# A change to a kernel

A Trainium2 kernel in raw Bass. Each change is traced through the code before it is run; then its result is given, and at the end why.

## The inputs

From the reference program:

~~~python
D_MODEL = 1024
BATCH = 1
SEQ = 512
DEPTH = 1
CTX_LEN = 256
GRID_W = 64
NA_HEADS = 8
HEAD_DIM = 64
NA_WIDTH = NA_HEADS * HEAD_DIM
NA_WIN_ROWS = 8
NA_WIN_COLS = 16
GM_GROUPS = 8
GM_CHUNK = 128
GM_WIDTH = D_MODEL // 2
GM_GROUP_DIM = GM_WIDTH // GM_GROUPS
PEER_HEADS = 8
PEER_N_KEYS = 128
PEER_EXPERTS = PEER_N_KEYS * PEER_N_KEYS
PEER_TOPK = 16
PEER_QDIM = 256
PEER_HALF = PEER_QDIM // 2
PEER_BLOCK = 128
ADA_CHUNKS = 6
EPS = 1e-6
NEG_INF = -1e30
IN_SPLITS = (NA_WIDTH, 2 * NA_WIDTH, 3 * NA_WIDTH, 3 * NA_WIDTH + GM_WIDTH,
             3 * NA_WIDTH + 2 * GM_WIDTH, 3 * NA_WIDTH + 2 * GM_WIDTH + D_MODEL)
IN_COLS = 3 * NA_WIDTH + 2 * GM_WIDTH + 2 * D_MODEL
ATT_HEADS = 8
ATT_KV_HEADS = 2
ATT_HEAD_DIM = 64
ATT_GROUP = ATT_HEADS // ATT_KV_HEADS
WINDOW = 128
ATT_BLOCK = 128
RET_HEADS = 4
RET_KEY_DIM = 128
RET_VAL_DIM = 256
RET_CHUNK = 128
D_FF = -(-8 * D_MODEL // (3 * 256)) * 256
ATT_Q_W = ATT_HEADS * ATT_HEAD_DIM
D_IN = sum(IN_WIDTHS)
def setup_inputs(seed=0):
    out = dict(first_inputs(seed))
    for name, value in second_inputs(seed + 1).items():
        if name != "x":
            out[name + "_2"] = value
    return out
def setup_inputs(seed=0):
    import zlib
    import numpy as np
    out = dict(_drawn_inputs(seed))
    spreads = {}
    factors = {'ctx': 4.958,
     'c_ctx': 3.24,
     'ada_b': 2.836,
     'norm1_g': 8.0,
     'norm2_g': 41.071,
     'na_rpb': 36.061,
     'gm_ln_g': 23.683,
     'gm_bs': 8.0,
     'final_g': 4.511,
     'norm_mix_2': 3.615,
     'att_sinks_2': 64.0,
     'ret_gn_gain_2': 8.0,
     'norm_ffn_2': 12.054,
     'final_norm_2': 8.012}
    for name, (base, spread) in spreads.items():
        noise = np.random.default_rng([zlib.crc32(name.encode()), seed]).standard_normal(out[name].shape)
        drawn = base * np.exp(spread * noise) if base else spread * noise
        out[name] = __import__('jax').numpy.asarray(drawn.astype(out[name].dtype))
    for name, factor in factors.items():
        out[name] = (out[name] * factor).astype(out[name].dtype)
    return out
~~~

## The kernel

This version passes the check below. Parts that the changes do not touch are left out, as marked.

~~~python
import math
from contextlib import ExitStack
import concourse.bass as bass
from concourse import mybir
F32 = mybir.dt.float32
FR = mybir.dt.float32r
U32 = mybir.dt.uint32
BF = mybir.dt.bfloat16
U16 = mybir.dt.uint16
ALU = mybir.AluOpType
ACT = mybir.ActivationFunctionType
AX_X = mybir.AxisListType.X
P = 128
D = 1024
KB = D // P
S = 512
TB = S // P
CTX = 256
R = 4
# ... lines 20 to 22 left out
NH = 8
SCALE = HD ** -0.5
# ... lines 25 to 29 left out
G0 = {}
NT = 0
for _name, _n in PARTS:
    G0[_name] = NT
# ... lines 34 to 36 left out
COLS = {}
# ... lines 38 to 43 left out
TD = TB - 1
FT = 16
FS = P // FT
SD = TD * P - FT
STEPS = SD // 4
ORDER = (TD, TD - 1, *range(TD - 1))
LEAD_IT = 9
GATE_IT = LEAD_IT + 1
# ... lines 52 to 66 stand in the diff
CONST0 = 48
MASKED = -3e38
class Tally:
# ... lines 70 to 76 left out
    def enter(self, reg, per):
        self.reg, self.per, self.first = reg, per, self.n
    def leave(self, times):
        assert self.n - self.first == self.per, (self.n - self.first, self.per)
        self.n, self.reg = self.first + self.per * times, None
# ... lines 82 to 86 left out
def build(nc, A, out):
    with ExitStack() as ctx:
        def sem(name):
            return ctx.enter_context(nc.semaphore(name))
        def allocator(stack):
            def tile(name, shape, dt=F32):
                big = 4 * math.prod(shape[1:]) >= 2048
                return stack.enter_context(nc.sbuf_tensor(name, shape, dt, align_bytes=1024 if big else 32))
            return tile
# ... lines 96 to 99 left out
        gsc = sb("gsc", [P, 3, KB])
        ident = sb("ident", [P, P])
        ones = sb("ones", [P, P])
        iota = sb("iota", [P, P])
        eps = sb("eps", [P, 1])
        eps2 = sb("eps2", [P, 1])
        fcol = sb("fcol", [P, 2, KB])
        rc = sb("rc", [P, TB])
# ... lines 108 to 111 left out
        rms, rstd = rr[:, 0, :], rr[:, 1, :]
        sc_row = rr[:, :, :].rearrange("p a b -> p (a b)")
        wraw = sb("wraw", [P, R, KB, P])
        whi = sb("whi", [P, R, KB, P], FR)
        wlo = sb("wlo", [P, R, KB, P], FR)
        X = sb("X", [P, KB, S])
        HH = sb("HH", [P, KB, S], FR)
        HL = sb("HL", [P, KB, S], FR)
        T = sb("T", [P, KB, S])
        m1 = ExitStack()
        a1 = allocator(m1)
        s2 = ExitStack()
        ada1 = allocator(s2)("ada1", [P, 16, D])
        s2.close()
        s2 = ExitStack()
# ... lines 127 to 133 left out
        s2 = ExitStack()
# ... lines 135 to 160 left out
        s2 = ExitStack()
        a2 = allocator(s2)
        SG = a2("SG", [P, 16, S])
# ... lines 164 to 169 left out
        GV = T[:, 4:8, :]
# ... lines 171 to 173 left out
        a1 = allocator(m1)
# ... lines 175 to 184 left out
        few_gates = a1("few_gates", [P, FT])
        few_wexp = a1("few_wexp", [P, FT])
        few_pick = a1("few_pick", [P, FT])
        s2 = ExitStack()
        a2 = allocator(s2)
        last = a2("last", [P, 2, NH, 16])
# ... lines 191 to 196 left out
        s2.close()
        s2 = ExitStack()
        a2 = allocator(s2)
        OI = a2("OI", [P, 8, P], FR)
# ... lines 201 to 207 stand in the diff
        SC = GS[:, 1, :, :].rearrange("p a b -> p (a b)").rearrange("p (b n k) -> p b n k", b=TB, n=16)
        keysT = T[:, 0:4, :].rearrange("p a b -> p (a b)").rearrange("p (n k) -> p n k", k=P)
        cand = T[:, 0:4, :].rearrange("p a b -> p (a b)").rearrange("p (h a b) -> p h a b", h=NH, a=16)
        small = T[:, 4:6, :].rearrange("p a b -> p (a b)").rearrange("p (t n a) -> p t n a", t=TB, n=16)
        tki = T[:, 6:8, :].rearrange("p a b -> p (a b)").bitcast(U32).rearrange("p (t n a) -> p t n a", t=TB, n=16)
        OJ = T[:, 0:4, :].rearrange("p q (t j) -> p q t j", j=P)
# ... lines 214 to 226 stand in the diff
        YFEW = T[:, 0:2, :].rearrange("p a b -> p (a b)")
        UROW = X[:, :, :].rearrange("p a b -> p (a b)").rearrange("p (n c) -> p n c", c=D)
        m1 = ExitStack()
        a1 = allocator(m1)
        ATH = a1("ATH", [P, 4, S], FR)
        ATL = a1("ATL", [P, 4, S], FR)
        OT = a1("OT", [P, 8, S])
        s2 = ExitStack()
        a2 = allocator(s2)
# ... lines 236 to 238 left out
        RV = a2("RV", [P, 4, D])
# ... lines 240 to 251 left out
        AE = flat[:, 0:1024].rearrange("p (b h k) -> p b h k", b=2, h=2)
# ... lines 253 to 256 left out
        s2 = ExitStack()
# ... lines 258 to 269 left out
        a1 = allocator(hid)
# ... lines 271 to 273 left out
        low_banks = ctx.enter_context(nc.psum_tensor("bank", [P, 4, S], F32))
        bank = [low_banks[:, b, :] for b in range(4)]
        x_row = low_banks[:, 2:4, :].rearrange("p b s -> p (b s)")
        pair = [ctx.enter_context(nc.psum_tensor(f"pair{b}", [P, 2, S], F32)) for b in range(2)]
# ... lines 278 to 284 left out
        act_dram = nc.dram_tensor("act_dram", (P, P, SD), F32).ap()
# ... lines 286 to 292 left out
        dot_act = sem("dot_act")
        row_added = sem("row_added")
        w_known = sem("w_known")
        w_hi = sem("w_hi")
        w_lo = sem("w_lo")
        tile_done = sem("tile_done")
        tile_evac = sem("tile_evac")
        ring_in = [sem(f"ring_in{s}") for s in range(R)]
        ada1_in = [sem(f"ada1_in{a}" + ("_or_gates" if a < 2 else "_or_few" if a < 6 else "")) for a in range(8)]
        gates_in = ada1_in[0:2]
        few_out, few_in, few_gate_out, few_gate_in = ada1_in[2:6]
        ada_used = sem("ada_used")
# ... lines 305 to 312 stand in the diff
        const2_in = sem("const2_in")
        n_eps = sem("n_eps")
        r_pv = sem("r_pv")
# ... lines 316 to 330 left out
        st_sum = sem("st_sum")
        st_root = sem("st_root")
# ... lines 333 to 399 left out
        g_out = [sem(f"g_out{b}") for b in range(2)]
        act_out = [sem(f"act_out{b}") for b in range(2)]
        pw = sem("pw")
        pw_hi = sem("pw_hi")
# ... lines 404 to 432 left out
        def bc(ap, axis, n):
            dims = [list(x) for x in ap.ap]
            dims.insert(axis, [0, n])
            return bass.AP(tensor=ap.tensor, offset=ap.offset, ap=dims)
# ... lines 437 to 455 left out
        def kept(j):
            return kept0[:, j - KEPT, :] if j < KEPT_GATES else kept1[:, j - KEPT_GATES, :]
# ... lines 458 to 461 left out
        def _(sp):
# ... lines 463 to 468 left out
            sp.dma_start(X[:, 0:4, :], A["x"][:, 0:4, :]).then_inc(x_in, 16)
# ... lines 470 to 482 left out
            def load_ada(a, slot):
# ... lines 484 to 487 left out
                sp.dma_start(adaw[:, slot, :], A["ada"][a - 16, :, :]).then_inc(ring_in[slot], 16)
# ... lines 489 to 515 left out
            sp.wait_ge(tile_evac, G0["wq"])
            sp.dma_start(x_dram[:, :, :], X[:, :, :]).then_inc(x_moved, 16)
# ... lines 518 to 526 left out
            def few_gates_over():
                sp.wait_ge(tk_gate, 1)
                sp.dma_start(few_gate_dram[:, :], gsel[few_tokens, TD - 1, :]).then_inc(few_gate_out, 16)
                sp.wait_ge(few_gate_out, 48)
                sp.dma_start(few_gates[:, :], few_gate_dram.rearrange("t (s f) -> (t s) f", f=FT)).then_inc(few_gate_in, 16)
            def store_g(b, part):
                sp.wait_ge(g_evac, min(b * 32 + 32, 2 * STEPS))
                sp.dma_start(gate_dram[8 * part:8 * part + 8, :, b, :].rearrange("g i c -> i g c"),
                             GS[:, b % 2, 32 * part:32 * part + 32, :].rearrange("p (g u) t -> p g (u t)", u=4))\
                    .then_inc(g_out[b % 2], 16)
            stored_at = [min(-(-16 * (b + 1) * GATE_TILES // STEPS), GATE_TILES) + 6 for b in range(2 * TD)]
            for n in range(GATE_TILES + TAIL):
# ... lines 539 to 541 left out
                for b in range(2 * TD):
                    if 0 <= n - stored_at[b] < 4:
                        store_g(b, n - stored_at[b])
# ... lines 545 to 551 stand in the diff
                sp.wait_ge(g_out[b], 64 * TD)
            for u in range(R):
                sp.wait_ge(act_out[u % 2], 16 * (u // 2 + 1))
# ... lines 555 to 560 left out
            for b in range(2):
                sp.wait_ge(act_out[b], 16 * KEPT // 2)
            def load_v(i, half, gates=True, stored=True):
                for u in range(R):
                    load_w(i * 4 + (G0["V"] + 4 + u), u)
                    if stored:
                        load_ag(i * 4 + (4 + u), u)
                if gates:
                    sp.wait_ge(pw_lo, i * 4 + 4)
                    load_gates(i + 2, half)
# ... lines 571 to 580 stand in the diff
                for u in range(4):
                    load_w(i * 4 + (G0["aq"] + u), u)
            sp.wait_ge(tile_evac, evac_before(G0["down"]))
            sp.dma_start(sc_row, bass.AP(tensor=A["fin"].tensor, offset=0, ap=[[0, P], [1, D]])).then_inc(fin_in, 16)
# ... lines 585 to 590 left out
        def _(pool):
            def lo(g, slot):
                pool.wait_ge(w_hi, g + 1)
                nc.gpsimd.tensor_tensor(wlo[:, slot, :, :].rearrange("p k c -> p (k c)"),
                                        wraw[:, slot, :, :].rearrange("p k c -> p (k c)"),
                                        whi[:, slot, :, :].rearrange("p k c -> p (k c)").bitcast(F32),
                                        ALU.subtract).then_inc(w_lo, 1)
# ... lines 598 to 608 left out
            def bias(pair):
                pool.dma_start(NB[:, pair % 2, :, :, :].rearrange("p h t k -> p (h t k)"), A["nab"][pair, :, :])\
                    .then_inc(bias_in[pair % 2], 16)
# ... lines 612 to 614 left out
            pool.dma_start(sc_row, bass.AP(tensor=A["c"].tensor, offset=0, ap=[[0, P], [1, D]])).then_inc(c2_in, 16)
# ... lines 616 to 618 left out
            for pair in range(2, 4):
                pool.wait_ge(na_add, 8 * (pair - 1))
# ... lines 621 to 643 left out
            def offsets_j(q):
                if q >= 4:
                    pool.wait_ge(og_ready, q - 3)
                nc.gpsimd.tensor_tensor(OJ[:, q % 4, :, :], bc(iota[:, :], 1, 4), bc(JTS[:, q * 4:q * 4 + 4], 2, P),
                                        ALU.subtract).then_inc(oj_ready, 1)
# ... lines 649 to 702 left out
        def _(act):
# ... lines 704 to 728 left out
            def root(b, dst, bias):
                nc.scalar.activation(dst, bank[b][:, :], ACT.Sqrt, bias=bias[:, 0:1], scale=1.0 / D).then_inc(st_root, 1)
# ... lines 731 to 752 left out
            def ada_rows(turn, c):
                act.wait_ge(ada_done, turn + 1)
                nc.scalar.activation(mrow[:, c, :], bank[7 - c // 2 * 2][:, :], ACT.Copy).then_inc(ada_row, 1)
# ... lines 756 to 773 left out
            for kb in range(KB):
                for ordered, tokens in ((HP, HH), (LP, HL)):
                    nc.scalar.activation(ordered[:, kb, :].rearrange("p (b r c) -> p r b c", b=TB, r=8),
                                         by_block(tokens[:, kb, :].bitcast(F32)), ACT.Copy).then_inc(v_blocks, 1)
# ... lines 778 to 782 left out
            def na_probs(n):
                for hh in range(2):
# ... lines 785 to 787 left out
                    nc.scalar.activation(E[:, n % 2, hh, :], bank[6 - 2 * (n % 2) + hh][:, :], ACT.Exp,
                                         bias=nmx[:, n % 3, hh:hh + 1], accum_out=nsum[:, n, hh:hh + 1])\
                        .then_inc(na_exp, 1)
            def na_evac(n):
                for hh in range(2):
# ... lines 793 to 795 left out
                    nc.scalar.activation(PT[:, n % 2, hh, :], bank[hh][:, :], ACT.Copy).then_inc(na_pt, 1)
            def na_high(m):
                act.wait_ge(na_y, m + 1)
                for dst, src in zip(by_token(YAH[:, m, :]), by_tile(Y[:, m, :, :].rearrange("p t q -> p (t q)"))):
                    ins = nc.scalar.activation(dst, src, ACT.Copy)
                ins.then_inc(na_hi, 1)
            na_probs(0)
            for b in range(TB):
# ... lines 804 to 807 left out
                nc.scalar.activation(VV[:, b, :], bank[b][:, :], ACT.Copy).then_inc(tile_evac, 1)
# ... lines 809 to 814 left out
            for u in range(4):
# ... lines 816 to 819 left out
                nc.scalar.activation(UT[:, u, :], bank[u][:, :], ACT.Gelu_apprx_tanh).then_inc(tile_evac, 1)
# ... lines 821 to 823 left out
            for b in (3, 2, 1, 0):
                nc.scalar.activation(GV[:, b, :], bank[4 + b][:, :], ACT.Gelu_apprx_tanh).then_inc(tile_evac, 1)
            act.wait_ge(gm_var, 4)
            nc.scalar.activation(st[:, 8:12], st[:, 4:8], ACT.Sqrt, bias=eps[:, 0:1]).then_inc(gm_root, 1)
# ... lines 828 to 833 left out
            for b in range(4):
                act.wait_ge(gm_y, b + 1)
                nc.scalar.activation(YBH[:, b, :], MX[:, b, :], ACT.Copy).then_inc(gm_hi, 1)
            for u in range(8):
                ahead(G0["pa"], u)
                if u >= 4:
                    for k in range(2):
                        kb = 2 * (u - 4) + k
                        act.wait_ge(mg_m, kb + 1)
                        nc.scalar.activation(HH[:, kb, :], T[:, kb, :], ACT.Copy).then_inc(mg_hi, 1)
# ... lines 844 to 849 left out
                    act.wait_ge(tile_evac, G0["out"] + u)
                    square(u - 1)
# ... lines 852 to 858 stand in the diff
                nc.scalar.activation(SC[:, :, n, :], bank[4 + n % 4].rearrange("p (b k) -> p b k", b=TB), ACT.Copy)\
                    .then_inc(sc_evac, 1)
            for n in range(16):
                ahead(G0["wq"], n)
                tile_ready(G0["wq"] + n)
                nc.scalar.activation(QP[:, n, :], bank[n % R], ACT.Copy).then_inc(tile_evac, 1)
# ... lines 865 to 869 left out
            for b in range(2):
                ins = nc.scalar.activation(sc_row[:, b * S:(b + 1) * S], x_row[:, b * S:(b + 1) * S], ACT.Copy)
            ins.then_inc(sc_evac, 1)
            for part, tokens in enumerate((HH, HL)):
                ins = nc.scalar.activation(few_tok[:, part, :, :].rearrange("p k (t s) -> p k t s", s=FS),
                                           bc(tokens[:, :, SD:TD * P].bitcast(F32), 3, FS), ACT.Copy)
            ins.then_inc(sc_evac, 1)
            def act_tile(j, u, evac_turns=None):
                tile_ready(j + G0["U"])
                if evac_turns is not None:
                    act.wait_ge(act_out[u % 2], evac_turns)
                nc.scalar.activation(actb[:, u % 2, :], bank[u % 2][:, 0:SD], ACT.Gelu_apprx_tanh).then_inc(tile_evac, 1)
                act.wait_ge(tile_evac, j + (G0["U"] + 1))
                act.dma_start(act_dram[j, :, :], actb[:, u % 2, :]).then_inc(act_out[u % 2], 16)
# ... lines 884 to 900 left out
            nc.scalar.activation(few_x, pair[0][:, :, :].rearrange("p b s -> p (b s)"), ACT.Copy).then_inc(sc_evac, 1)
# ... lines 902 to 905 left out
            def gate_high(h, stored=None):
                act.wait_ge(g_done, h + 1)
                if stored is not None:
                    act.wait_ge(g_out[h // 32 % 2], stored)
                t = 2 * (h % 32)
                high = bank[4 + h % 3].rearrange("p (t w j) -> p w j t", t=2, w=2)[:, 0]
                nc.scalar.activation(GS[:, h // 32 % 2, :, t:t + 2], high, ACT.Copy).then_inc(g_high, 1)
# ... lines 913 to 915 left out
            ahead(G0["U"], 4 * GATE_IT)
            for n in range(STEPS + 2):
# ... lines 918 to 920 left out
                for u in range(units(n) // 8, units(n + 1) // 8):
                    gate_tile(u)
                    if u < GATE_TILES - 1:
                        ahead(G0["U"], 4 * GATE_IT + u + 1)
            with act.Fori(GATE_IT + GATE_TILES // 4, KEPT // 4) as i:
                u_iteration(i)
            def act_kept(j):
# ... lines 928 to 940 stand in the diff
                    pw_tile(u - 1, u - 1)
                act_kept(124 + u)
            def dots_act(a, b):
                act.wait_ge(dot_done, b + FT)
                if a == 0:
                    nc.scalar.activation(acts[:, P:DOTS], dots[:, P:DOTS], ACT.Gelu_apprx_tanh)
                nc.scalar.activation(acts[:, a:b], dots[:, a:b], ACT.Gelu_apprx_tanh).then_inc(dot_act, 1)
            def v_tiles(i):
                for u in range(4):
                    ahead(G0["V"], u, i)
                    pw_tile(i * 4 + (u + 3), (u + 3) % R)
            dots_act(0, ACTS[0])
            with act.Fori(0, 12) as i:
                v_tiles(i)
            dots_act(ACTS[0], ACTS[1])
# ... lines 956 to 963 stand in the diff
            ahead(G0["V"] + 124, 1)
            ahead(G0["V"] + 124, 2)
            act.wait_ge(f_cols, 1)
            for kb in range(KB):
                act.wait_ge(res_done, kb + 1)
                nc.scalar.activation(HH[:, kb, :], X[:, kb, :], ACT.Identity, scale=fcol[:, 0, kb:kb + 1])\
# ... lines 970 to 975 left out
            act.wait_ge(st_sum, 1 + 1)
            root(7, rms, eps2)
# ... lines 978 to 981 left out
            def rv_rows(h):
# ... lines 983 to 985 left out
                for b in range(TB):
                    for i in range(2):
                        n = 2 * h + i
                        ins = nc.scalar.activation(RV[:, b, n * 256:(n + 1) * 256], bank[4 * h + b][:, i * 256:(i + 1) * 256],
                                                   ACT.Identity, scale=rc[:, b:b + 1], accum_out=rsum[:, b, n:n + 1])
                ins.then_inc(rv_raw, 1)
# ... lines 992 to 998 left out
            def at2_exp(n):
# ... lines 1000 to 1003 left out
                for hh in range(2):
                    ins = nc.scalar.activation(AE[:, n % 2, hh, k0:256], pair[n % 2][:, hh, k0:256], ACT.Exp,
                                               bias=ams[:, 0, n, hh:hh + 1], accum_out=ams[:, 1, n, hh:hh + 1])
                ins.then_inc(at_exp, 1)
            def at2_turned(n):
# ... lines 1009 to 1012 left out
                nc.scalar.activation(APT[:, n % 2, :, k0:256], pair[n % 2][:, :, 256 + k0:512], ACT.Copy).then_inc(at_pt, 1)
# ... lines 1014 to 1017 left out
            def ret_out(h):
                act.wait_ge(r_pv, 4 * h + 4)
                for vb in range(2):
                    ins = nc.scalar.activation(OT[:, 2 * h + vb, :], bank[2 + vb][:, :], ACT.Copy)
                ins.then_inc(r_oc, 1)
# ... lines 1023 to 1025 left out
            def at2_high(t):
                act.wait_ge(at_rows, t + 1)
                nc.scalar.activation(ATH[:, t, :], bank[t % 2][:, :], ACT.Copy).then_inc(at_hi, 1)
# ... lines 1029 to 1050 left out
            for k in range(8):
# ... lines 1052 to 1055 left out
                if k:
                    act.wait_ge(rg_mul, k)
                    nc.scalar.activation(RH[:, k - 1, :], T[:, k - 1, :], ACT.Copy).then_inc(rg_hi, 1)
            act.wait_ge(rg_mul, 8)
            nc.scalar.activation(RH[:, 7, :], T[:, 7, :], ACT.Copy).then_inc(rg_hi, 1)
# ... lines 1061 to 1075 left out
            for k in range(9):
                if k < 8:
                    ahead(G0["out2"], k)
                if k:
# ... lines 1080 to 1083 left out
                    nc.scalar.activation(HH[:, k - 1, :], X[:, k - 1, :], ACT.Identity,
                                         scale=col("ffn2", k - 1)).then_inc(raw_hi, 1)
# ... lines 1086 to 1112 left out
            def fin_scale(tb):
                act.wait_ge(fin_gain, tb + 1)
                act.wait_ge(fin_inv, tb + 1)
                nc.scalar.activation(four(T[:, 2 * tb + 1, :]), token_block(2 * tb + 1), ACT.Identity,
                                     scale=fin[:, 3, tb:tb + 1]).then_inc(fin_odd, 1)
            for tb in range(TB):
                fin_square(2 * tb)
                act.wait_ge(fin_sq, 3 * tb + 1)
                nc.scalar.activation(fin[:, 2, tb:tb + 1], fin[:, 0, tb:tb + 1], ACT.Identity, bias=eps[:, 0:1],
                                     scale=1.0 / D).then_inc(fin_sq, 1)
# ... lines 1123 to 1126 left out
                nc.scalar.activation(fin[:, 0, tb:tb + 1], fin[:, 1, tb:tb + 1], ACT.Sqrt, bias=fin[:, 2, tb:tb + 1],
                                     scale=1.0 / D).then_inc(fin_root, 1)
            fin_scale(TB - 1)
        @block.tensor
        def _(pe):
# ... lines 1132 to 1170 left out
            def sum_up(b, a, rows_, first=True, last=True):
                return pe.matmul(bank[b][:, :], rows_, a, start=first, stop=last)
            def norm_sum(width, added):
                pe.wait_ge(n_acc, added)
                pe.matmul(bank[4][:, 0:width], ones[:, :], T[:, 0, 0:width], start=True, stop=True).then_inc(n_sum, 1)
            def ada_half(c, half):
                pe.wait_ge(ada1_in[2 * c + half], 32)
                for p in (2 * half, 2 * half + 1):
                    for j in range(2):
                        r = 64 * (p % 2) + 32 * j
                        mm = pe.matmul(bank[7 - c // 2 * 2][r:r + 32, :], cpad[:, 2 * p + j, :],
                                       ada1[:, 4 * c + p, j * S:(j + 1) * S], start=(half == 0), stop=(half == 1))
                if half:
                    mm.then_inc(ada_done, 1)
# ... lines 1185 to 1187 left out
            def ada_turn(turn, c):
                pe.wait_ge(ada_row, turn + 1)
                a0, a1 = COLS["pick"]
# ... lines 1191 to 1193 left out
                mm.then_inc(ada_col, 1)
            def warm(n):
                pe.wait_ge(w_hi, 1)
                for _ in range(n):
                    pe.matmul(bank[2][:, :], whi[:, 0, 0, :], whi[:, 0, 0:4, :].rearrange("p k c -> p (k c)"), start=True, stop=True)
            def queries(tiles, half, blocks=range(4)):
                for kb in range(4 * half + blocks[0], 4 * half + blocks[-1] + 1):
                    pe.wait_ge(n_lo, kb + 1)
                    done = [three(bank[u][:, :], whi[:, u, kb, :], wlo[:, u, kb, :], HH[:, kb, :], HL[:, kb, :], kb == 0,
# ... lines 1203 to 1205 left out
                        mm.then_inc(tile_done, 1)
            pe.wait_ge(silu_c, 1)
            ada_half(0, 0)
# ... lines 1209 to 1221 stand in the diff
            pe.wait_ge(w_lo, G0["q"] + 3)
            queries((2,), 0)
            ada_turn(2, 1)
# ... lines 1225 to 1343 left out
            def layer(name, split, e0=0, xh=HH, xl=HL):
# ... lines 1345 to 1347 left out
                if COUNT[name] > 4:
                    with pe.Fori(1, COUNT[name] // 4) as i:
                        for u in range(4):
# ... lines 1351 to 1360 stand in the diff
                pe.wait_ge(tile_evac, G0["wq"] + n + 1)
                if n >= 4:
# ... lines 1363 to 1367 left out
            for n in range(2, 16):
                g = G0["wq"] + n
# ... lines 1370 to 1373 left out
            for kb in range(KB):
                for part, first in ((HH, True), (HL, False)):
                    mm = pe.matmul(x_row[:, kb * P:(kb + 1) * P], part[:, kb, TD * P:S].bitcast(F32), ident[:, :],
                                   start=first, stop=not first)
            mm.then_inc(sc_done, 1)
            def u_blocks(g, slot, kbs):
                for kb in kbs:
# ... lines 1381 to 1383 left out
                    mm = three(bank[slot % 2][:, 0:SD], whi[:, slot, kb, :], wlo[:, slot, kb, :], HH[:, kb, 0:SD],
                               HL[:, kb, 0:SD], kb == 0, kb == KB - 1)
                    if kb == KB - 1:
# ... lines 1387 to 1393 stand in the diff
                for part in range(2):
# ... lines 1395 to 1400 stand in the diff
            for u in range(3):
                u_tile(G0["U"] + 4 * LEAD_IT + u, u)
            pe.wait_ge(tk_gate, 1)
            pe.wait_ge(sc_evac, 19)
            for tb in range(TD):
                pe.transpose(bank[6][:, tb * P:(tb + 1) * P], gsel[:, tb, :], ident[:, :])
                pe.transpose(bank[4][:, tb * P:(tb + 1) * P], seli[:, tb, :], ident[:, :])
                mm = pe.transpose(bank[5][:, tb * P:(tb + 1) * P], selj[:, tb, :], ident[:, :])
            mm.then_inc(gt_turned, 1)
            u_tile(G0["U"] + 4 * LEAD_IT + 3, 3)
# ... lines 1411 to 1451 left out
            pe.wait_ge(row_added, V_ROWS.index(DOTS - 1) + 1)
# ... lines 1453 to 1458 left out
            pe.wait_ge(row_added, DOTS)
# ... lines 1460 to 1489 left out
            sum_up(7, SUMA, EPSONES, first=False).then_inc(st_sum, 1)
# ... lines 1491 to 1669 left out
        def _(v):
            chain = Tally()
            def then(ins):
                ins.then_inc(dve, 1)
                chain.add()
                v.wait_ge(dve, chain.at())
# ... lines 1676 to 1692 left out
            def reciprocal(dst, src, roots):
                v.wait_ge(st_root, roots)
                then(nc.vector.reciprocal(dst, src))
            def add_square(k, squared, added):
                v.wait_ge(st_sq, squared + k + 1)
                if k > 1:
                    v.wait_ge(st_acc, added + k - 1)
                nc.vector.tensor_tensor(T[:, 0, :], T[:, 0, :], T[:, k, :], ALU.add).then_inc(st_acc, 1)
# ... lines 1701 to 1753 left out
            def query_tile(u):
                v.wait_ge(tile_done, G0["q"] + u + 1)
                for dst, src in zip(by_tile(QT[:, u, :, :].rearrange("p t q -> p (t q)")), by_token(bank[u][:, :])):
                    ins = nc.vector.tensor_scalar(dst, src, SCALE, None, ALU.mult)
# ... lines 1758 to 1795 left out
            def na_low(m):
                v.wait_ge(na_hi, m + 1)
                for dst, src, high in zip(by_token(YAL[:, m, :]), by_tile(na_rows_of(m)), by_token(YAH[:, m, :])):
                    ins = nc.vector.tensor_tensor(dst, src, high.bitcast(F32), ALU.subtract)
                ins.then_inc(na_lo, 1)
# ... lines 1801 to 1805 left out
            nc.vector.reciprocal(ninv[:, :, :], nsum[:, :, :]).then_inc(na_inv, 1)
# ... lines 1807 to 1813 left out
            def ada_rows(a0, a1):
                for a in range(a0, a1):
                    v.wait_ge(ring_in[a % R], 16 * (a // R - 3))
# ... lines 1817 to 1819 left out
            for tb in range(TB):
                ins = nc.vector.bn_stats(bn[:, tb, :], GV[:, tb, :])
            then(ins)
            for tb in range(TB):
                ins = nc.vector.bn_aggr(st[:, 2 * tb + 16:2 * tb + 18], bn[:, tb, :])
# ... lines 1825 to 1829 left out
            for tb in range(TB):
                nc.vector.tensor_scalar(GV[:, tb, :], GV[:, tb, :], st[:, 2 * tb + 16:2 * tb + 17],
                                        st[:, 12 + tb:13 + tb], ALU.subtract, ALU.mult).then_inc(gm_vn, 1)
# ... lines 1833 to 1858 left out
            for u in range(4):
                v.wait_ge(tile_done, G0["pb"] + u + 1)
                nc.vector.tensor_tensor(SG[:, 8 + 2 * u, :], bank[u][:, :], SG[:, 8 + 2 * u, :], ALU.mult)
                ins = nc.vector.tensor_tensor(SG[:, 9 + 2 * u, :], bank[4 + u][:, :], SG[:, 9 + 2 * u, :], ALU.mult)
                ins.then_inc(tile_evac, 1)
# ... lines 1864 to 1871 left out
            def residual(ps, kb, gate):
                xk = X[:, kb, :]
                if gate is None:
                    return nc.vector.tensor_tensor(xk, ps, xk, ALU.add)
                return nc.vector.scalar_tensor_tensor(xk, ps, gate, xk, ALU.mult, ALU.add)
# ... lines 1877 to 1889 stand in the diff
            dotted = [0]
            def dot():
# ... lines 1892 to 1900 left out
            def sixteen(lists, values, indices, count, settled):
                for n in range(count):
                    ins = nc.vector.max(values(n)[:, 0:8], lists(n))
                settled(ins)
                for n in range(count):
                    ins = nc.vector.max_index(indices(n)[:, 0:8], values(n)[:, 0:8], lists(n))
                settled(ins)
                for n in range(count):
                    ins = nc.vector.match_replace(lists(n), values(n)[:, 0:8], lists(n), MASKED)
                settled(ins)
                for n in range(count):
                    ins = nc.vector.max(values(n)[:, 8:16], lists(n))
                settled(ins)
                for n in range(count):
                    ins = nc.vector.max_index(indices(n)[:, 8:16], values(n)[:, 8:16], lists(n))
# ... lines 1916 to 1920 left out
            def topk(n):
                tb = ORDER[n]
                turns = [0]
                def settled(ins):
                    ins.then_inc(dve, 1)
# ... lines 1926 to 1940 left out
                nc.vector.tensor_tensor(gsel[:, tb, :].rearrange("p (h k) -> p h k", h=NH), bv[:, :, :], bc(bv[:, :, 0], 2, 16),
                                        ALU.subtract).then_inc(tk_diff, 1)
# ... lines 1943 to 1968 left out
            nc.vector.tensor_scalar(which[:, 1, :], selj[:, TD, :], float(G0["V"] * P), None, ALU.add).then_inc(rows_known, 1)
            topk(1)
            first, second = seli[:, TD - 1, :], selj[:, TD - 1, :]
# ... lines 1972 to 1981 left out
            nc.vector.tensor_tensor(by_head, by_head, bc(hs[:, 1, :], 2, 16), ALU.mult).then_inc(tk_gate, 1)
            v.wait_ge(gt_turned, 1)
            nc.vector.tensor_copy(JTS[:, 0:SD], bank[5][:, 0:SD]).then_inc(j_rows, 1)
            nc.vector.tensor_copy(ITS[:, 0:SD], bank[4][:, 0:SD])
            then(nc.vector.tensor_copy(GHT[:, :], bank[6][:, 0:SD]))
            nc.vector.tensor_tensor(GLT[:, :], bank[6][:, 0:SD], GHT[:, :].bitcast(F32), ALU.subtract).then_inc(gt_split, 1)
            v.wait_ge(gt_split, 1)
            def window(i):
# ... lines 1990 to 1993 left out
                for w, gates in enumerate((GHT, GLT)):
                    ins = nc.vector.tensor_copy(gate_window[:, P:P + 2 * m].rearrange("p (n w t) -> p n w t", w=2, t=4)[:, :, w, :],
# ... lines 1996 to 2028 left out
            def lo(g, slot):
                v.wait_ge(w_hi, g + 1)
                nc.vector.tensor_tensor(wlo[:, slot, :, :].rearrange("p k c -> p (k c)"),
                                        wraw[:, slot, :, :].rearrange("p k c -> p (k c)"),
                                        whi[:, slot, :, :].rearrange("p k c -> p (k c)").bitcast(F32),
                                        ALU.subtract).then_inc(w_lo, 1)
            def expert_weights(i):
# ... lines 2036 to 2044 stand in the diff
                lo(G0["U"] + t, t % R)
                while dotted[0] < PSUM_DOTS + (t - U_POOL + 1) * tail_dots // (P - U_POOL):
                    dot()
            def pw_product(j, slot, peeled=False):
                if j < KEPT:
                    v.wait_ge(ring_in[slot], 128 + 16 * (j // R + 1))
                if j % 4 == 0:
# ... lines 2052 to 2067 stand in the diff
            nc.vector.tensor_tensor(fcol[:, 0, :], cols[:, a:a + KB], cols[:, b:b + KB], ALU.mult).then_inc(f_cols, 1)
            for u in range(3):
                pw_product(u, u, peeled=True)
# ... lines 2071 to 2075 left out
            v.wait_ge(dot_act, 1)
            v.wait_ge(few_gate_in, 48)
            then(nc.vector.tensor_tensor(few_wexp[:, :], acts[:, P:DOTS], few_gates[:, :], ALU.mult))
# ... lines 2079 to 2103 left out
            for kb in range(KB + 1):
# ... lines 2105 to 2107 left out
                if kb:
                    v.wait_ge(raw_hi, kb)
                    v.wait_ge(res_done, kb)
                    nc.vector.scalar_tensor_tensor(HL[:, kb - 1, :], X[:, kb - 1, :], fcol[:, 0, kb - 1:kb],
                                                   HH[:, kb - 1, :].bitcast(F32), ALU.mult, ALU.subtract).then_inc(raw_lo, 1)
# ... lines 2113 to 2125 left out
            v.wait_ge(st_root, 1 + 1)
            nc.vector.reciprocal(rstd, rms).then_inc(mx_r, 1)
# ... lines 2128 to 2138 left out
            nc.vector.tensor_copy(rc[:, :], bank[7][:, 0:TB]).then_inc(mx_rc, 1)
# ... lines 2140 to 2156 left out
            def at2_mask(n):
                t, a = n // 4, n % 4
                v.wait_ge(at_s, n + 1)
                if n == 0:
                    v.wait_ge(alibi_in, 16 * DOTS // R + 16)
# ... lines 2162 to 2239 left out
            for k in range(8):
                g = G0["ga2"] + k
                scaled_tile(g, T[:, k, :], g % R).then_inc(tile_evac, 1)
                ins = nc.vector.scalar_tensor_tensor(X[:, k, :], X[:, k, :], col("fin1", k), rms, ALU.mult, ALU.mult)
# ... lines 2244 to 2417 left out
~~~

## The check

Each version is built for the chip and then run in the instruction-level simulator with its race detector on. The run must end, and the outputs must be finite and agree with the reference within bounds. A version can fail by a data race, a semaphore race, a deadlock, NaN or inf, wrong values, a read of memory that it has not written, or a refusal by the build. The simulator fills memory that was never written with NaN and refuses most reads of bytes that still belong to an earlier tile.

## Change 1, to the kernel above

~~~diff
--- before.py
+++ after.py
@@ -52,15 +52,15 @@
 GATE_TILES = 60
 TAIL = P - 4 * GATE_IT - GATE_TILES
 U_POOL = 4 * GATE_IT + GATE_TILES + 3
-FETCH_AT = 11
+FETCH_AT = 13
 DOTS_TOP = (0, 6, 11, 11)
 TOP_DOTS = sum(DOTS_TOP)
 GATE_DOT = 3
 PSUM_DOTS = TOP_DOTS + STEPS // GATE_DOT
 U_DOTS = 96
 DOTS = P + FT
-V_DOT_TILES = [j for j in range(P) if j % 2][:DOTS - U_DOTS]
-ACTS = (60, 100, P)
+V_DOT_TILES = [9 * m // 4 + 1 for m in range(48)][:DOTS - U_DOTS]
+ACTS = (60, 100, 116, P)
 V_ROWS = [k for j in range(P) for k in ((j, P + (j + 1) // (FS - 1) - 1) if (j + 1) % (FS - 1) == 0 and (j + 1) // (FS - 1) <= FT else (j,))]
 KEPT = 112
 KEPT_GATES = 120
@@ -201,7 +201,7 @@
         OG = a2("OG", [P, 2, 2, 4, P], FR)
         s2.close()
         s2 = ExitStack()
-        kept0 = allocator(s2)("kept0", [P, KEPT_GATES - KEPT, SD])
+        kept0 = allocator(s2)("kept0", [P, KEPT_GATES - KEPT, TD * P])
         s2.close()
         m1.close()
         QP = GS[:, 0, :, :].rearrange("p a b -> p (a b)").rearrange("p (n t) -> p n t", t=S)
@@ -214,13 +214,13 @@
         ITS, JTS = T[:, 4, :], T[:, 5, :]
         m1 = ExitStack()
         a1 = allocator(m1)
-        AJ = a1("AJ", [P, R, SD])
+        AJ = a1("AJ", [P, R, TD * P])
         GJ = a1("GJ", [P, 2, 4 * TD * P])
         WH = a1("WH", [P, R, SD], FR)
         WL = a1("WL", [P, R, SD], FR)
         VROW = a1("VROW", [P, R, D])
         YROW = a1("YROW", [P, D])
-        kept1 = a1("kept1", [P, P - KEPT_GATES, SD])
+        kept1 = a1("kept1", [P, P - KEPT_GATES, TD * P])
         m1.close()
         few_x = T[:, 6:8, :].rearrange("p a b -> p (a b)")
         few_tok = T[:, 0:4, :].rearrange("p (a k) (b c) -> p a (k b) c", a=2, c=P)
@@ -305,8 +305,8 @@
         n_acc = sem("n_acc")
         ada_done = sem("ada_done")
         ada_row = sem("ada_row")
-        ada_col = sem("ada_col")
-        n_rows = sem("n_rows")
+        ada_col = sem("ada_col_or_n2_row")
+        n_rows = sem("n_rows_or_n2_inverse")
         c_in = sem("c_in")
         x_in = sem("x_in")
         const_in = sem("const_in")
@@ -545,7 +545,7 @@
             def load_ag(j, slot, peeled=False):
                 if not peeled:
                     sp.wait_ge(pw_lo, j - R + 1)
-                sp.dma_start(AJ[:, slot, :], act_dram[j, :, :]).then_inc(ring_in[slot], 16)
+                sp.dma_start(AJ[:, slot, 0:SD], act_dram[j, :, :]).then_inc(ring_in[slot], 16)
             def load_gates(g, half):
                 sp.dma_start(GJ[:, half, :], gate_dram[g, :, :, :].rearrange("i b c -> i (b c)")).then_inc(gates_in[half], 16)
             for b in range(2):
@@ -571,10 +571,11 @@
             with sp.Fori(0, 12) as i:
                 for half in range(2):
                     load_v(i * 2 + half, half)
-            load_v(24, 0)
+            for i in range(24, 28):
+                load_v(i, i % 2, stored=i + 1 < KEPT // 4)
             sp.wait_ge(dot_done, DOTS)
             sp.dma_start(X[:, :, :], x_dram[:, :, :]).then_inc(x_moved, 16)
-            for i in range(25, 31):
+            for i in range(28, 31):
                 load_v(i, i % 2, i < 30, i + 1 < KEPT // 4)
             n = (NT - G0["aq"]) // 4
             with sp.Fori(0, n) as i:
@@ -852,7 +853,9 @@
             act.wait_ge(tile_evac, G0["out"] + KB)
             square(KB - 1)
             act.wait_ge(st_sum, 1)
-            root(4, rms, eps)
+            for b in range(2):
+                ins = nc.scalar.activation(rc[:, 2 * b:2 * b + 2], pair[b][:, :, 0], ACT.Sqrt, bias=eps[:, 0:1], scale=1.0 / D)
+            ins.then_inc(st_root, 1)
             norm_apply(S, lambda kb: mod[:, 24 + kb, 0:1], HH)
             def scores_out(n):
                 act.wait_ge(sc_done, n + 1)
@@ -928,13 +931,13 @@
                 tile_ready(j + G0["U"])
                 if j == KEPT_GATES:
                     act.wait_ge(g_out[1], 64 * TD)
-                nc.scalar.activation(kept(j), bank[j % 2][:, 0:SD], ACT.Gelu_apprx_tanh).then_inc(tile_evac, 1)
+                nc.scalar.activation(kept(j)[:, 0:SD], bank[j % 2][:, 0:SD], ACT.Gelu_apprx_tanh).then_inc(tile_evac, 1)
             for j in range(KEPT, 124):
                 ahead(G0["U"], j)
                 act_kept(j)
             def pw_tile(j, slot):
                 act.wait_ge(pw, j + 1)
-                nc.scalar.activation(WH[:, slot, :], AJ[:, slot, :], ACT.Copy).then_inc(pw_hi, 1)
+                nc.scalar.activation(WH[:, slot, :], AJ[:, slot, 0:SD], ACT.Copy).then_inc(pw_hi, 1)
             for u in range(4):
                 ahead(G0["U"], 124 + u)
                 if u:
@@ -956,8 +959,11 @@
             with act.Fori(12, 24) as i:
                 v_tiles(i)
             dots_act(ACTS[1], ACTS[2])
+            with act.Fori(24, 28) as i:
+                v_tiles(i)
+            dots_act(ACTS[2], ACTS[3])
             load_roots()
-            with act.Fori(24, 31) as i:
+            with act.Fori(28, 31) as i:
                 v_tiles(i)
             ahead(G0["V"] + 124, 0)
             pw_tile(127, 127 % R)
@@ -1209,13 +1215,11 @@
             pe.wait_ge(const_in, CONST0)
             norm_sum(S, KB - 1)
             ada_half(0, 1)
+            ada_half(2, 0)
+            ada_half(2, 1)
             ada_turn(0, 0)
-            ada_half(2, 0)
-            warm(4)
-            ada_half(2, 1)
-            warm(1)
             ada_turn(1, 2)
-            warm(6)
+            warm(7)
             pe.wait_ge(w_lo, G0["q"] + 2)
             queries((0, 1), 0)
             ada_chunk(1)
@@ -1351,10 +1355,27 @@
                             t = G0[name] + u
                             columns(i * 4 + t, t % R, i * 4 + (t - e0), xh, xl).then_inc(tile_done, 1)
             layer("out", (mg_lo, 0))
+            def token_sums(k, first):
+                for tb in range(TB):
+                    mm = pe.matmul(bank[4 + tb][:, 0:1], T[:, k, tb * P:(tb + 1) * P], ones[:, 0:1], start=first, stop=not first)
+                return mm
+            def unread(n):
+                for _ in range(n):
+                    pe.matmul(bank[2][:, :], whi[:, G0["wq"] % R, 0, :], whi[:, G0["wq"] % R, 0:4, :].rearrange("p k c -> p (k c)"),
+                              start=True, stop=True)
             pe.wait_ge(st_acc, KB - 2)
-            sum_up(4, T[:, 0, :], ones[:, :], last=False)
+            token_sums(0, True)
+            pe.wait_ge(w_hi, G0["wq"] + 1)
+            pe.wait_ge(tile_evac, G0["out"] + KB - 1)
+            unread(3)
             pe.wait_ge(st_sq, KB)
-            sum_up(4, T[:, KB - 1, :], ones[:, :], first=False).then_inc(st_sum, 1)
+            token_sums(KB - 1, False).then_inc(st_sum, 1)
+            unread(2)
+            pe.wait_ge(n_rows, KB + 1)
+            for tb in range(TB):
+                mm = pe.matmul(bank[6][:, tb * P:(tb + 1) * P], bc(rc[:, tb], 1, P), ident[:, :], start=True, stop=True)
+            mm.then_inc(ada_col, 1)
+            unread(7)
             column_pair(G0["wq"], G0["wq"], (n_lo, 2 * KB))
             pe.wait_ge(keys_in, 16)
             def scores(n):
@@ -1387,7 +1408,7 @@
                         mm.then_inc(tile_done, 1)
             def u_tile(g, slot):
                 u_blocks(g, slot, range(KB))
-            for u in range(4):
+            for u in range(2):
                 u_tile(G0["U"] + u, u)
             pe.wait_ge(sc_evac, 18)
             for kb in range(KB):
@@ -1395,6 +1416,8 @@
                     mm = pe.matmul(bank[4 + kb // 4][:, kb % 4 * P:(kb % 4 + 1) * P], few_tok[:, part, kb, :], ident[:, :],
                                    start=(part == 0), stop=(part == 1))
             mm.then_inc(sc_done, 1)
+            for u in range(2, 4):
+                u_tile(G0["U"] + u, u)
             with pe.Fori(1, LEAD_IT) as i:
                 for u in range(4):
                     u_tile(i * 4 + (G0["U"] + u), u)
@@ -1877,13 +1900,15 @@
             for k in range(8):
                 v.wait_ge(tile_done, G0["out"] + k + 1)
                 residual(bank[k % R][:, :], k, mod[:, 16 + k, 0:1]).then_inc(tile_evac, 1)
-                if k >= 2:
-                    add_square(k - 1, 0, 0)
-            reciprocal(rstd, rms, 1)
+                if 1 <= k < KB - 1:
+                    add_square(k, 0, 0)
+            v.wait_ge(st_root, 1)
+            nc.vector.reciprocal(rc[:, :], rc[:, :]).then_inc(n_rows, 1)
             v.wait_ge(gsc_ready, 2)
+            v.wait_ge(ada_col, 5)
             for kb in range(KB + 1):
                 if kb < KB:
-                    nc.vector.scalar_tensor_tensor(T[:, kb, :], X[:, kb, :], gsc[:, 2, kb:kb + 1], rstd, ALU.mult,
+                    nc.vector.scalar_tensor_tensor(T[:, kb, :], X[:, kb, :], gsc[:, 2, kb:kb + 1], bank[6][:, :], ALU.mult,
                                                    ALU.mult).then_inc(n_scaled, 1)
                 if kb:
                     low_block(kb - 1, S, HH, HL, lambda kb: mod[:, 24 + kb, 0:1])
@@ -2036,9 +2061,10 @@
                 four_acts, gates = acts[:, 4 * i:4 * i + 4], gsel[:, TD, :][:, 4 * i:4 * i + 4]
                 if i:
                     v.wait_ge(row_added, V_ROWS.index(4 * i - 1) + 1)
-                v.wait_ge(dot_act, 1 + (4 * i + 4 > ACTS[0]) + (4 * i + 4 > ACTS[1]))
+                v.wait_ge(dot_act, 1 + sum(4 * i + 4 > k for k in ACTS[:3]))
                 nc.vector.tensor_tensor(wexp[:, :], four_acts, gates, ALU.mult).then_inc(w_known, 1)
                 v.wait_ge(w_known, i + 1)
+            then(nc.vector.memset(kept0[:, :, SD:TD * P], 0.0))
             v.wait_ge(w_lo, G0["U"] + U_POOL)
             tail_dots = U_DOTS - PSUM_DOTS
             for t in range(U_POOL, P):
@@ -2052,16 +2078,18 @@
                     v.wait_ge(gates_in[j // 4 % 2], 32 + 16 * (j // 8 + 1))
                 if not peeled:
                     v.wait_ge(tile_done, j + (G0["V"] - R + 1))
-                given = AJ[:, slot, :] if j < KEPT else kept(j)
+                acts_j = AJ[:, slot, :].rearrange("p (b t) -> p b t", t=64)
                 gates_j = GJ[:, j // 4 % 2, :].rearrange("p (b u t) -> p b u t", u=4, t=64)[:, :, j % 4, :]
-                b = SD // 64
-                nc.vector.tensor_tensor(AJ[:, slot, 64 * b:SD], given[:, 64 * b:SD], gates_j[:, b, 0:SD - 64 * b], ALU.mult)
-                whole = [z[:, 0:64 * b].rearrange("p (b t) -> p b t", t=64) for z in (AJ[:, slot, :], given)]
-                nc.vector.tensor_tensor(whole[0], whole[1], gates_j[:, 0:b, :], ALU.mult).then_inc(pw, 1)
+                given = acts_j if j < KEPT else kept(j).rearrange("p (b t) -> p b t", t=64)
+                nc.vector.tensor_tensor(acts_j, given, gates_j, ALU.mult).then_inc(pw, 1)
             def pw_low(j, slot):
                 v.wait_ge(pw_hi, j + 1)
-                nc.vector.tensor_tensor(WL[:, slot, :], AJ[:, slot, :], WH[:, slot, :].bitcast(F32), ALU.subtract)\
+                nc.vector.tensor_tensor(WL[:, slot, :], AJ[:, slot, 0:SD], WH[:, slot, :].bitcast(F32), ALU.subtract)\
                     .then_inc(pw_lo, 1)
+            v.wait_ge(g_out[0], 64 * TD)
+            v.wait_ge(g_out[1], 64 * TD)
+            nc.vector.memset(kept1[:, :, SD:TD * P], 0.0)
+            then(nc.vector.memset(AJ[:, :, SD:TD * P], 0.0))
             a = COLS["fin1"][0]
             nc.vector.tensor_tensor(fcol[:, 1, :], cols[:, a:a + KB], cols[:, a:a + KB], ALU.mult)
             b = COLS["mix2"][0]
~~~

### Trace

1. The diff, hunk by hunk.
- Constants: `FETCH_AT` 11→13; `V_DOT_TILES` respaced; `ACTS` gains 116.
- `kept0`, `AJ`, `kept1`: rows widen from SD=368 to TD*P=384.
- `ada_col` and `n_rows` get new names and one more role each.
- SP: `AJ` loads go to columns 0:SD; the X reload moves from after `load_v(24)` to after `load_v(27)`.
- ACT: the norm-2 root becomes two [P,2] reads of `pair` into `rc`; kept and pw slices change; the V loop splits at 28.
- PE: `ada_half(2, ·)` moves before `ada_turn(0, 0)` and the warm-ups are cut; norm-2 sums go per token into banks 4 to 7, then broadcast into bank 6, with filler matmuls in bank 2; U tiles 2 and 3 move after the few-token matmuls.
- DVE: `add_square` comes one trip earlier; `rc` reciprocal; bank 6 replaces `rstd`; three memsets; one product per tile.

2. Dot tiles. `DOTS` is 144, so the slice keeps 48 entries, from m=0 → tile 1 to m=47 → 105+1=106. They are increasing, distinct and below 128.
`dots_act` waits for b+16: 76, 116, 132, 144. With U_DOTS=96, 116 is met at m=19, tile 43; 132 at m=35, tile 79; 144 at tile 106.
ACT reaches these after `pw_tile` 50 (11*4+6), 98 and 114, so none needs a product that lies behind the wait.

3. Expert weights. For i=14, 60>60 is false, so the wait is 1; i=15 gives 2; i=25 (104>100) gives 3; i=29 (120>116) gives 4. Acts 116..119 come from the fourth call. The slices [0,60), [60,100), [100,116), [116,128) cover all 128. `load_roots()` follows the last Gelu. The loop placing `expert_weights` is left out; ACT's fourth call needs product 114 and dot tile 106.

4. X reload. Does `sp.wait_ge(dot_done, DOTS)` stop loads that the dots need? `load_v(27)` fetches weights for tiles 112..115 before the wait; the last dot is at 106. `stored=i + 1 < KEPT // 4` is 28<28, false at i=27, whose activations would be 112..115, kept on chip; i=24..26 store through 111. Gate loads still run through i=29. X is overwritten only after dot 144 has read UROW. The row fetches and every use of `FETCH_AT` are left out; nothing printed contradicts them.

5. Space. AJ is 4*384*4=6144 bytes, formerly 5888 followed by a 1024-aligned buffer. GJ 12288, WH and WL 5888 each on 6144 strides, VROW 16384, YROW 4096 put kept1 at 51200, ending at 63488. GS holds 2*128*64*4=65536 bytes; its declaration is left out, but the wait on `g_out[1]` for kept1 fits this overlay. kept0 is 8*384*4=12288 bytes. It reuses the s2 region that holds OI, 8*128*4=4096, and OG, 16*128*4=8192, together 12288. The peak does not rise from kept0.

6. AJ and kept1 memsets. They may land on GS bytes still being stored. The added waits are `g_out[0]` and `g_out[1]` at 64*3=192: three blocks of each parity, four parts, 16 each, which is every store. Does this block a store? SP issues them by n=66+3=69 in an 88-trip loop, and DVE stands past its whole U tail, so its `lo` work for those loads is done.
ACT's kept writes and SP's AJ loads touch columns 0:368, the memsets 368:384: disjoint bytes. The kept1 memset carries no semaphore, but the following AJ memset does, through `then`, on VectorE's in-order queue, before the products read either buffer.

7. kept0 memset. It lies over OI and OG, which PE reads in gate matmuls. Is DVE past them? It stands after the gate loop in program order. `g_evac` gates the last block's stores at `2 * STEPS`=184 and ACT's high copy waits `g_done`; the DVE low evacuation is in left-out lines, and combining low with the ACT-written high needs `g_high`. Nothing printed puts the memset before the last evacuation. ACT then writes the other columns.

8. Full-width product. `acts_j` and `gates_j` are both [P,6,64], 6*64=384; GJ's 1536 elements are 6*4*64. Are the gates of the last 16 tokens finite? `h` ends at 183, so in block 5 t ends at 2*23+1=47, and columns 48:64 of GS half 1 hold block 3's values, written and finite; stores copy all 64 columns into DRAM, so GJ is fully written. Zero times finite stays zero in the AJ tail, and WH and WL read 0:SD only.

9. Ada reorder. `ada_half(0)` uses bank 7, `ada_half(2)` bank 5. `ada_done` still counts c=0 then c=2. Could `ada_turn(0, 0)` now overwrite chunk 2 in bank 5 before ACT reads it? Its target is left out. In the passing order `ada_half(2, 0)`, waiting only on its DMA, would have written over that target unsynchronised, so bank 5 is not the target. `ada_half` waits only for loads, so no cycle forms.

10. Norm-2 squares. `1 <= k < KB - 1` gives k=1..6, six increments, matching `st_acc >= KB - 2`. At trip k DVE needs `st_sq >= k+1`; ACT squares k after `tile_evac >= out+k+1`, which the residual just above increments. ACT's `ahead` before it refills a slot whose tile PE has finished: with U_POOL's +3, `ahead(out, 7)` makes out+10, in the slot of out+6, done by trip 6. No cycle.

11. Fillers. Could `pe.wait_ge(w_hi, G0["wq"] + 1)` deadlock, with ACT waiting on `st_sum`? With that three-tile lead, `ahead(out, 5)` makes out+8=wq before ACT's wait. Bank 2 last held out tile 6; `tile_evac >= out+7` means tile 6 is evacuated. DVE may still read tile 7 in bank 3, a different bank. The whi slot stays until wq tile 0 runs, later on PE.

12. Token sums. Out is [128,1], lhsT is T[:,k,128 tokens], rhs ones[:,0:1]: fp32, legal. The two passes accumulate in four separate banks, and the fillers' `start=True` clears bank 2 only, so `first_mm` clears no open group. `st_sum` sits on the last matmul, and the Trainium skill's TensorE page states that matmuls complete in program order. `pair[b][:, :, 0]` gives column 0 of banks 4+2b and 5+2b, so `rc[:, tb]` is the root for block tb, assuming the left-out bank list continues pair by pair, as `few_x` from `bank[4 + kb // 4]` confirms.

13. Broadcast. DVE waits `st_root >= 1`, inverts rc, increments `n_rows`; PE waits KB+1. Earlier `n_rows` increments are left out. `ada_col` is one per turn, four chunks, so the fifth is the broadcast. out[m,n]=Σ rc[p,tb]*ident[p,n]=rc[n,tb], right on every partition. Bank 6 was read by ACT before `st_root`, so no conflict. Four `start=True` writes into disjoint columns clear bits, not data, per the Trainium skill's PSUM page. DVE's op has one PSUM tensor, legal. Scores write bank 6 only after `column_pair` has waited for the last `n_lo`, after all scaling reads. T[:,0] and T[:,7] are rewritten after `st_sum` via ACT.

14. U split. Tiles 0 and 1 fill banks 0 and 1; the few-token matmuls use banks 4 and 5 after `sc_evac >= 18`, past the scores' evacuation. ACT previously had to evacuate tile 0 before `sc_done`, since tile 2 needs bank 0; now `sc_done` comes sooner with the same count. Either ACT order drains.

15. Weighing. The riskiest access is the kept0 memset over OI/OG, placed after the gate loop; next is the `n_rows` count, whose base is left out. AJ and kept1 are closed by the two `g_out` waits at 192. No printed line leads to a fault, so the forecast is that the version passes.

Verdict before the run: it passes the check (chance of passing: 80 in 100).

### Result

The version passed the check. It also gave the right result on a Trainium2 chip.

## Why change 1 passed

A near version produced NaN or inf:

~~~text
NonfiniteError: act_dram has 47104 nan elements, 100%
~~~

From that version to this one:

~~~diff
--- before.py
+++ after.py
@@ -573,5 +573,5 @@
                     load_v(i * 2 + half, half)
             for i in range(24, 28):
-                load_v(i, i % 2)
+                load_v(i, i % 2, stored=i + 1 < KEPT // 4)
             sp.wait_ge(dot_done, DOTS)
             sp.dma_start(X[:, :, :], x_dram[:, :, :]).then_inc(x_moved, 16)
~~~

The easiest place to break is the split of the V loader. `load_v(i, ...)` fetches weights and activations for tiles 4i+4 to 4i+7, so for these trips 24 to 26 reach at most tile 111 and trip 27 reaches 112 to 115. `KEPT` is 112: from there `act_kept` writes activations into `kept(j)` in SBUF, and `pw_product` takes `kept(j)` when `j < KEPT` is false, so no printed line stores those tiles to `act_dram`. In the passing version `stored=i + 1 < KEPT // 4` is 28 < 28 at trip 27, hence false, and `load_ag` is skipped.

The near version's `load_v(i, i % 2)` left `stored=True`, so trip 27 issued `sp.dma_start(AJ[:, slot, 0:SD], act_dram[j, :, :])` for rows nobody had written. The message fits exactly: one row is 128 * 368 = 47104 elements, all NaN. The deciding rule comes from the check: memory never written holds NaN. Before the change, trip 27 lay in `range(25, 31)`, whose call already passed `i + 1 < KEPT // 4`; moving it into the new loop needed that argument too. What the stray load would do on a chip is not run.

The trace in hindsight. The forecast was right. Step 4 decided it: it evaluated "28<28, false at i=27", gave tiles 112 to 115 to that trip and 111 as the last stored tile, all of which recount. The passing result settles for this check doubts whose lines are left out, among them the location of `FETCH_AT` uses (step 4), the size of `GS` (step 5), the low evacuation before the `kept0` memset (step 7), the target of `ada_turn` (step 9), the lead of `ahead` (steps 10 and 11), and the earlier counts of `n_rows` and `ada_col` (step 13). Step 9 inferred its target from the earlier passing order instead of a printed line.

To carry over. When trips of a software-pipelined loader move into another loop, recompute for each moved trip the tile it prefetches, here 4i+4 and up, and check that the conditional argument of the old call still guards the first tile past the stored range.
